# A change to a kernel

A Trainium2 kernel in raw Bass. Each change is traced through the code before it is run; then its result is given, and at the end why.

## The inputs

From the reference program:

~~~python
D_MODEL = 1024
BATCH = 1
SEQ = 1024
DEPTH = 1
DEC_BATCH = 8
DEC_SEQ = 1
PAST_LEN = 2048
PAGE_SIZE = 128
MIX_WIDTH = D_MODEL
MLA_WIDTH = D_MODEL // 2
GLA_WIDTH = MIX_WIDTH - MLA_WIDTH
MLA_HEADS = 4
MLA_V = MLA_WIDTH // MLA_HEADS
MLA_NOPE = 128
MLA_ROPE = 64
Q_RANK = (3 * D_MODEL) // 8
KV_RANK = D_MODEL // 4
MLA_SCALE = (MLA_NOPE + MLA_ROPE) ** -0.5
ROPE_THETA = 10000.0
Q_BLOCK = 128
GLA_HEADS = 4
GLA_DV = GLA_WIDTH // GLA_HEADS
GLA_DK = GLA_DV // 2
GATE_RANK = 16
GATE_TAU = 16.0
GLA_CHUNK = 64
D_FF = 4 * D_MODEL
ALPHA = (2.0 * DEPTH) ** 0.25
BETA = (8.0 * DEPTH) ** -0.25
EPS = 1e-5
IN_SIZES = (Q_RANK, KV_RANK, MLA_ROPE, GLA_HEADS * GLA_DK, GLA_HEADS * GLA_DK,
            GLA_WIDTH, GATE_RANK, GLA_WIDTH)
IN_COLS = sum(IN_SIZES)
kernel_name = 'hymba_mla_gla_deepnorm_decode_step'
_drawn_inputs = setup_inputs
def setup_inputs(seed: int = 0) -> dict:
    key = jax.random.key(seed)
    ks = jax.random.split(key, 24)
    n_pages = PAST_LEN // PAGE_SIZE
    n_used = DEC_BATCH * n_pages
    n_phys = n_used + n_used // 4
    nrm = jax.random.normal
    f32 = jnp.float32
    L = DEPTH
    page_table = jax.random.permutation(ks[5], n_phys)[:n_used].reshape(DEC_BATCH, n_pages).astype(jnp.int32)
    return {
        'x_prompt': nrm(ks[0], (BATCH, SEQ, D_MODEL), f32),
        'x_sample': nrm(ks[1], (DEC_BATCH, DEC_SEQ, D_MODEL), f32),
        'cache_ckv': nrm(ks[2], (L, n_phys, PAGE_SIZE, KV_RANK), f32),
        'cache_krope': nrm(ks[3], (L, n_phys, PAGE_SIZE, MLA_ROPE), f32),
        'state_gla': 0.5 * nrm(ks[4], (L, DEC_BATCH, GLA_HEADS, GLA_DK, GLA_DV), f32),
        'page_table': page_table,
        'w_in': nrm(ks[6], (L, D_MODEL, IN_COLS), f32) * D_MODEL ** -0.5,
        'mla_q_norm': 1.0 + 0.02 * nrm(ks[7], (L, Q_RANK), f32),
        'mla_w_uq': nrm(ks[8], (L, Q_RANK, MLA_HEADS * (MLA_NOPE + MLA_ROPE)), f32) * Q_RANK ** -0.5,
        'mla_kv_norm': 1.0 + 0.02 * nrm(ks[9], (L, KV_RANK), f32),
        'mla_w_uk': nrm(ks[10], (L, KV_RANK, MLA_HEADS, MLA_NOPE), f32) * KV_RANK ** -0.5,
        'mla_w_uv': nrm(ks[11], (L, KV_RANK, MLA_HEADS, MLA_V), f32) * (BETA * KV_RANK ** -0.5),
        'gla_w_gate2': nrm(ks[12], (L, GATE_RANK, GLA_HEADS * GLA_DK), f32) * GATE_RANK ** -0.5,
        'gla_b_gate': 0.1 * nrm(ks[13], (L, GLA_HEADS * GLA_DK), f32),
        'gla_norm': 1.0 + 0.02 * nrm(ks[14], (L, GLA_DV), f32),
        'w_out': nrm(ks[15], (L, MIX_WIDTH, D_MODEL), f32) * (BETA * MIX_WIDTH ** -0.5),
        'ln1_g': 1.0 + 0.02 * nrm(ks[16], (L, D_MODEL), f32),
        'ln1_b': 0.02 * nrm(ks[17], (L, D_MODEL), f32),
        'mlp_w1': nrm(ks[18], (L, D_MODEL, D_FF), f32) * (BETA * D_MODEL ** -0.5),
        'mlp_w2': nrm(ks[19], (L, D_FF, D_MODEL), f32) * (BETA * D_FF ** -0.5),
        'ln2_g': 1.0 + 0.02 * nrm(ks[20], (L, D_MODEL), f32),
        'ln2_b': 0.02 * nrm(ks[21], (L, D_MODEL), f32),
    }
def setup_inputs(seed=0):
    import zlib
    import numpy as np
    out = dict(_drawn_inputs(seed))
    spreads = {}
    factors = {'cache_ckv': 7.721,
     'cache_krope': 8.0,
     'mla_q_norm': 8.0,
     'mla_w_uk': 2.968,
     'gla_norm': 25.905,
     'ln1_g': 7.692,
     'ln1_b': 7.842,
     'ln2_g': 8.718,
     'ln2_b': 8.11}
    for name, (base, spread) in spreads.items():
        noise = np.random.default_rng([zlib.crc32(name.encode()), seed]).standard_normal(out[name].shape)
        drawn = base * np.exp(spread * noise) if base else spread * noise
        out[name] = __import__('jax').numpy.asarray(drawn.astype(out[name].dtype))
    for name, factor in factors.items():
        out[name] = (out[name] * factor).astype(out[name].dtype)
    return out
~~~

## The kernel

This version passes the check below. Parts that the changes do not touch are left out, as marked.

~~~python
from contextlib import ExitStack
import concourse.bass as bass
from concourse import mybir
ALU = mybir.AluOpType
ACT = mybir.ActivationFunctionType
AX = mybir.AxisListType
F32 = mybir.dt.float32
F32R = mybir.dt.float32r
U32 = mybir.dt.uint32
I32 = mybir.dt.int32
P = 128
D = 1024
TP, NB = 1024, 8
T = TP + NB
BLK = T // 3
KD = D // P
TT = TP // P + 1
QR, KVR, ROPE, NOPE = 384, 256, 64, 128
HEADS, DK, DV, GR = 4, 64, 128, 16
CH = 64
NCH = TP // CH
PAST, PAGE = 2048, 128
PAGES = PAST // PAGE
# ... lines 24 to 35 left out
ROW_CQ, ROW_CKV, ROW_KR, ROW_GQ, ROW_GK, ROW_GV, ROW_GG = 0, 3, 5, 6, 8, 10, 14
# ... lines 37 to 47 left out
CONST_W = _at
def tok(t):
    return (t * P, P) if t < TP // P else (TP, NB)
def hymba_step(nc, a, out, scratch, zs, hvs, w2s):
    with ExitStack() as ctx:
        def sem(name):
            return ctx.enter_context(nc.semaphore(name))
        def sb(at, name, shape, dt=F32):
            assert at % 8 == 0, name
            with nc.sbuf_tensor(name + "_below", [P, at], F32):
                with nc.sbuf_tensor(name, shape, dt) as t:
                    return t
# ... lines 60 to 63 left out
        PERSIST = 8 + CONST_W + 40 + NB * PAGES
        mixT = sb(PERSIST, "mixT", [P, KD, T])
        AREA = PERSIST + KD * T
# ... lines 67 to 91 left out
            def wait(self, eng, key):
                eng.wait_ge(self.full_sem, self.full0 + self.at[key] + 1)
# ... lines 94 to 114 left out
        at = AREA
        xTh = sb(at, "xTh", [P, KD, T], F32R); at += KD * T
        xTl = sb(at, "xTl", [P, KD, T], F32R); at += KD * T
        xraw = sb(PERSIST, "x_T_raw", [P, KD, T])
# ... lines 119 to 152 left out
        GLA_IN = AREA + 28352
# ... lines 154 to 161 left out
        o_all = sb(PERSIST, "o_units", [P, NU, KVR])
        qb = sb(PERSIST + NU * KVR, "q_blocks", [P, NB, 4, 3, 32])
        pex = sb(PERSIST + 7168, "p_decode", [P, 2, PG * 32])
        pet = sb(PERSIST + 7680, "p_decode_T", [P, 2, PG, 32])
# ... lines 166 to 197 left out
        def load_pages(eng, u, dst, lo, done):
# ... lines 199 to 201 left out
            for j, page in enumerate(regs):
                src = a["pages"][bass.ds(page, 1)].rearrange("o p c -> (o p) c")[:, lo:lo + dst.shape[-1]]
                eng.dma_start(dst[:, u % 2, j, :], src).then_inc(done[u % 2], 16)
# ... lines 205 to 289 left out
        def act_project(act):
# ... lines 291 to 297 left out
            for m in range(ROW_GG):
# ... lines 299 to 303 left out
                if m <= ROW_KR:
                    dst = dcq[:, m, :] if m < ROW_CKV else dck[:, m - ROW_CKV, :] if m < ROW_KR else dkr[0:ROPE, :]
                    act.activation(dst, psum[0:min(M, ROPE) if m == ROW_KR else P, 3 * (m % 2) + 2, BLK - NB:BLK], ACT.Copy).then_inc(dc_done, 1)
# ... lines 307 to 521 left out
        def dve_decode(dve, p):
# ... lines 523 to 647 left out
            if p == UV_AT:
                key = ("uv",)
                gb.wait(dve, key)
                gb.free(dve.tensor_copy(mixT[:, 0:4, TP:T], gb.of(key)[:, 0:32].rearrange("p (h b) -> p h b", h=HEADS)), key)
# ... lines 652 to 693 left out
        kz = [mixT[0:NB, 1 + 2 * r, 0:TP].rearrange("p (b c) -> p b c", b=4) for r in range(2)]
        state = [mixT[:, 2 * r, 0:TP].rearrange("p (b f v) -> p b f v", b=4, f=2) for r in range(2)]
# ... lines 696 to 722 left out
        def sp_gla_v(sp, t):
            if t == 0:
                stored(sp, ROW_GG - 1), stored(sp, ROW_GG - 2)
                sp.dma_start(gs[:], scratch[ROW_GQ:ROW_GG, :, TP:T].rearrange("m p t -> p m t")).then_inc(gs_loaded, 16)
# ... lines 727 to 1049 left out
            o = gout[:, t0:t1].rearrange("p t (h v) -> p (t h) v", h=4)
            ins = dve.tensor_tensor(o, o, grs[:, 4 * t0:4 * t1].unsqueeze(2).broadcast_to([P, 4 * (t1 - t0), DV]), ALU.mult)
            if t1 in (NORM_A, 8):
                ins.then_inc(gon_done, 1)
        def gated(dve, t):
            key = ("gT", t)
            c = slice(t * P, (t + 1) * P)
            gb.wait(dve, key)
            if t == 0:
                dve.wait_ge(silu_done, 1)
                dve.wait_ge(proj_out, NT)
            gb.free(dve.scalar_tensor_tensor(mixT[:, 4:8, c], gb.of(key).rearrange("p (h c) -> p h c", h=4), cols[:, GN:GN + 1],
                                             mixT[:, 4:8, c], ALU.mult, ALU.mult), key)
        def dve_gla(dve):
            for s in range(SLOTS, SLOTS + 3):
                dve_slot(dve, s)
            dve_rstd_rms(dve, 0)
            dve.sem_inc(rk_done, 1)
            lo_of(dve, "wr"), lo_of(dve, "cq0")
            for s in range(SLOTS + 3, SLOTS + 6):
                dve_slot(dve, s)
            lo_of(dve, "cq1"), lo_of(dve, "cq2")
            gated(dve, 2), gated(dve, 3), gated(dve, 4)
            variance(dve, 1)
            dve_ckv_scaled(dve, 0), dve_ckv_scaled(dve, 1)
            rstd_gla(dve, 1)
            normed(dve, NORM_A, 8)
            dve.tensor_tensor(os_[:], os_[:], grs[:, 32:36].unsqueeze(2).broadcast_to([P, 4, DV]), ALU.mult).then_inc(osn_done, 1)
            for t in range(NORM_A, 8):
                gated(dve, t)
            gated_sample(dve)
        def gated_sample(dve):
            key = ("gTs",)
            gb.wait(dve, key)
            for f in range(2):
                g = mixT[:, 4 + 2 * f:6 + 2 * f, TP:T]
                o = gb.of(key)[:, 2 * P * f:2 * P * (f + 1)].rearrange("p (b d) -> p d b", d=32)[:, 0:2, :]
                ins = dve.scalar_tensor_tensor(g, o, cols[:, GN:GN + 1], g, ALU.mult, ALU.mult)
            gb.free(ins, key)
        def pool_gla(pool):
            dq.wait(pool, ("val", NU - 1))
            pool.memset(qt[:], 0.0).then_inc(gz_done, 1)
            pool.memset(kh[:], 0.0).then_inc(gz_done, 1)
            pool.memset(hist[:, 0], 0.0).then_inc(gz_done, 1)
            pool.memset(am[:], 0.0).then_inc(gz_done, 1)
            stored(pool, ROW_GG - 1), stored(pool, ROW_GG - 2)
            pool.memset(qd[:], 0.0).then_inc(gz_done, 1)
            pool.wait_ge(ks_done, 1)
            gb.wait(pool, ("oM",))
            for r in range(2):
                pool.tensor_tensor(kz[r], ks[:].unsqueeze(1).broadcast_to([NB, 4, 256]), ident[0:NB, 4 * r:4 * r + 4].unsqueeze(2).broadcast_to([NB, 4, 256]),
                                   ALU.mult).then_inc(kz_done, 1)
        def newton(dve, y, v, tmp):
            dlink(dve, dve.tensor_tensor(tmp, y, y, ALU.mult))
            dlink(dve, dve.scalar_tensor_tensor(tmp, tmp, -0.5, v, ALU.mult, ALU.mult))
            dlink(dve, dve.scalar_tensor_tensor(y, tmp, 1.5, y, ALU.add, ALU.mult))
        at = AREA
        cqh, cql = (sb(at + i * 3 * TP, f"cq_{n}", [P, 3, TP], F32R) for i, n in enumerate(("hi", "lo"))); at += 6 * TP
        ckh, ckl = (sb(at + i * 2 * TP, f"ckv_{n}", [P, 2, TP], F32R) for i, n in enumerate(("hi", "lo"))); at += 4 * TP
        krh, krl = (sb(at + i * TP, f"krope_{n}", [P, TP], F32R) for i, n in enumerate(("hi", "lo"))); at += 2 * TP
        qrs = sb(at, "qrope_stacked", [P, HEADS, TP], F32R)
        qrl = [sb(PERSIST + 2 * i * T, f"qrope_lo{i}", [P, TP], F32R) for i in range(2)]
        cqsq = sb(at, "cq_squares", [P, 3, TP]); at += 4 * TP
        V_AT = at
        vh, vl = (sb(at + i * 4096, f"v_{n}", [P, 8, 512], F32R) for i, n in enumerate(("hi", "lo"))); at += 8192
        LOOP_AT = at
        pth, ptl = (sb(at + i * 4096, f"pT_{n}", [P, 8, 512], F32R) for i, n in enumerate(("hi", "lo"))); at += 8192
        prow = sb(at, "p_rows", [P, 2, TP]); at += 2 * TP
        qo = [sb(at + i * TP, f"q_odd_{n}", [P, TP], F32R) for i, n in enumerate(("hi", "lo"))]; at += 2 * TP
        knh, knl = (sb(at + i * TP, f"kn_{n}", [P, TP], F32R) for i, n in enumerate(("hi", "lo"))); at += 2 * TP
# ... lines 1120 to 1125 stand in the diff
        stat = sb(at, "softmax_stats", [P, 4, 8]); at += 32
        rvar, rstdc, rtmp = (sb(at + 16 * i, n, [P, 2, 8]) for i, n in enumerate(("rms_var", "rms_rstd", "rms_tmp"))); at += 48
        rqs, nrqs = (sb(at + 8 * i, n, [P, 8]) for i, n in enumerate(("q_scale", "q_scale_negative"))); at += 16
        assert at <= 53200
        cqraw = sb(V_AT + 128, "cq_raw", [P, 3, TP])
        krd, krs = (sb(V_AT + 128 + n * TP, name, [P, TP]) for n, name in ((4, "krope_twice"), (5, "krope_swapped")))
        assert V_AT + 128 + 6 * TP <= STAGE_AT
        at = STAGE_AT + 2 * T
        assert V_AT + 8 * TP <= at
        ckraw = sb(at + T, "ckv_raw", [P, 2, TP]); at += T + 2 * TP
        wrraw = sb(at, "wqrope_raw", [P, 2, 3, P]); at += 768
        wrh, wrl = (sb(at + i * 768, f"wqrope_{n}", [P, 2, 3, P], F32R) for i, n in enumerate(("hi", "lo"))); at += 1536
        assert at <= GLA_IN + 16 * P
        xr = sb(GLA_IN + 16 * P, "q_rope_in", [P, 2, TP])
        ntmp = sb(GLA_IN + 16 * P + 2 * TP, "rope_tmp", [P, TP])
        cksq = [mixT[:, 1 + 2 * r, 0:TP] for r in range(2)]
        rope = [mixT[:, 1 + 2 * r, 0:TP] for r in range(2)]
        M_TASKS = [("bc", 0), ("bc", 1)]
        for pr in range(2):
            M_TASKS += [("qr", pr, 0), ("qr", pr, 1)] + [("nq",)] * pr + [("qs", pr, 0), ("qs", pr, 1)]
        M_TASKS += [("v", t) for t in range(8)]
        mb = Banks("mla_setup_bank", list(range(6)), M_TASKS)
        cq_loaded, ck_loaded = sem("mla_cq_loaded"), sem("mla_ckv_loaded")
        kr_loaded, KR_BASE, rope_loaded, ROPE_BASE, wr_loaded, WR_BASE = gr_loaded, 48, s_const, 32, duq_loaded, 32
        cksq_done, cqsq_done, cqsum_done, rv_done, rr_done, rk_done, rq_done = (sem("mla_" + n) for n in (
            "ckv_squares", "cq_squares", "cq_squares_summed", "rms_var", "rms_root", "rstd_k", "rstd_q"))
        mh_done, ml_done, cks_done, rows_stored, dnew_stored = (sem("mla_" + n) for n in ("hi", "lo", "ckv_scaled", "latent_stored", "new_latent_stored"))
        qs_stacked, QS_BASE = dnew_stored, 32
        kr_done, qx_done, qrope_done = sem("krope_done"), sem("qrope_in"), sem("qrope_done")
        C2 = [slice(b * 512, b * 512 + 512) for b in range(2)]
        SPLITS = ["wr", "cq0", "cq1", "cq2", "ck0", "ck1", "uv", "q0", "kr", "q1"] + [f"v{t}" for t in range(8)]
        def split_parts(name):
            if name == "wr":
                return wrh[:], wrl[:], wrraw[:], None
            if name == "uv":
                return wuvh[:], wuvl[:], uvd[:], None
            if name[:2] == "ck":
                k = int(name[2])
                return ckh[:, k], ckl[:, k], ckraw[:, k], None
            if name[:2] == "cq":
                k = int(name[2])
                return cqh[:, k], cql[:, k], cqraw[:, k], cols[:, QN + k:QN + k + 1]
            if name == "kr":
                return krh[:], krl[:], krd[:], None
            if name[0] == "q":
                i = int(name[1])
                return qrs[:, 2 * i], qrl[i][:], xr[:, i], None
            t = int(name[1])
            return vh[:, t], vl[:, t], mb.of(("v", t)), None
        def hi_of(act, name):
            h, _, s, g = split_parts(name)
            if name in ("q0", "q1"):
                i, hh = int(name[1]), half(1)
                act.activation(qrs[hh, 2 * i + 1], xr[hh, i], ACT.Copy)
            if g is None:
                act.activation(h, s, ACT.Copy).then_inc(mh_done, 1)
            else:
                act.activation(h, s, ACT.Copy, scale=g).then_inc(mh_done, 1)
        def lo_of(dve, name):
            h, l, s, g = split_parts(name)
            dve.wait_ge(mh_done, SPLITS.index(name) + 1)
            if g is None:
                ins = dve.tensor_tensor(l, s, h.bitcast(F32), ALU.subtract)
            else:
                ins = dve.scalar_tensor_tensor(l, s, g, h.bitcast(F32), ALU.mult, ALU.subtract)
            if name[0] == "v":
                mb.free(ins, ("v", int(name[1])))
            else:
                ins.then_inc(ml_done, 1)
        def split(eng, name):
            eng.wait_ge(ml_done, SPLITS.index(name) + 1)
        def passes(pe, o, pairs, stop=True, start=True):
            n = 3 * len(pairs)
            for i, (w, x) in enumerate((w, x) for (wh, wl), (xh, xl) in pairs for w, x in ((wh, xh), (wh, xl), (wl, xh))):
                mm = pe.matmul(o, w, x, start=(start and i == 0), stop=(stop and i == n - 1))
            return mm
# ... lines 1202 to 1205 left out
        def sp_ckv_in(sp):
            gb.read(sp, ("uv",))
            sp.wait_ge(dnew_stored, 32)
            sp.dma_start(ckraw[:], scratch[ROW_CKV:ROW_CKV + 2, :, 0:TP].rearrange("m p t -> p m t")).then_inc(ck_loaded, 16)
        def sp_heads_in(sp):
            sp.wait_ge(winl_done, NT)
            sp.wait_ge(proj_mm, NT - 1)
            sp.dma_start(cqraw[:], scratch[ROW_CQ:ROW_CQ + 3, :, 0:TP].rearrange("m p t -> p m t")).then_inc(cq_loaded, 16)
            for i in range(2):
                sp.dma_start(krd[ROPE * i:ROPE * i + ROPE, :], scratch[ROW_KR, 0:ROPE, 0:TP]).then_inc(kr_loaded, 16)
# ... lines 1216 to 1224 left out
            for i in range(2):
                sp.dma_start(rope[i], r[:, i, 0:TP]).then_inc(rope_loaded, 16)
        def sp_mla_in(sp):
            sp.wait_ge(proj_mm, NT)
            for i in range(2):
                for j in range(2):
                    sp.dma_start(krs[ROPE * i + 32 * j:ROPE * i + 32 * j + 32, :],
                                 scratch[ROW_KR, 32 * (1 - j):32 * (1 - j) + 32, 0:TP]).then_inc(kr_loaded, 16)
# ... lines 1233 to 1237 left out
            for i in range(2):
                if i:
                    sp.wait_ge(qs_stacked, QS_BASE + 32)
                split(sp, f"q{i}")
                sp.dma_start(qrs[half(0), 2 * i + 1].bitcast(F32), qrl[i][half(1), :].bitcast(F32)).then_inc(qs_stacked, 16)
                sp.dma_start(qrs[half(1), 2 * i].bitcast(F32), qrl[i][half(0), :].bitcast(F32)).then_inc(qs_stacked, 16)
# ... lines 1244 to 1255 left out
        def pe_rope_in(pe, pr):
            for b in range(2):
                mb.begin(pe, ("qr", pr, b))
                mb.full(passes(pe, mb.of(("qr", pr, b)), [((wrh[:, pr, k], wrl[:, pr, k]), (cqh[:, k, C2[b]], cql[:, k, C2[b]])) for k in range(3)]))
        def pe_rope_swap(pe, pr):
            for b in range(2):
                mb.begin(pe, ("qs", pr, b))
                pe.wait_ge(qx_done, 2 * pr + b + 1)
                mb.full(pe.matmul(mb.of(("qs", pr, b)), const("swap"), xr[:, pr, C2[b]], start=True, stop=True))
        def pe_mla_in(pe):
            pe.wait_ge(proj_out, NT)
            pe.wait_ge(rk_done, 1)
            for b in range(2):
                mb.begin(pe, ("bc", b))
                for j in range(4):
                    t = 4 * b + j
                    mm = pe.matmul(mb.of(("bc", b))[:, j * P:(j + 1) * P], rstdc[:, 0, t:t + 1].broadcast_to([P, P]), ident, start=True, stop=True)
                mb.full(mm)
            split(pe, "cq2")
            pe_rope_in(pe, 0)
            for t in range(NORM_A, 8):
                pe_gla_task(pe, ("gT", t))
            pe_gla_task(pe, ("gTs",))
            pe_rope_swap(pe, 0)
            pe_rope_in(pe, 1)
            mb.begin(pe, ("nq",))
            pe.wait_ge(cqsum_done, 2)
            mb.full(pe_norm_sums(pe, mb.of(("nq",)), cqsq[:, 0]))
            pe_rope_swap(pe, 1)
            gb.read(pe, ("gT", 7)), gb.read(pe, ("gTs",))
            split(pe, "ck1")
            pe_qk(pe, -1)
            split(pe, "uv")
            for t in range(8):
                mb.begin(pe, ("v", t))
                c = slice(t * P, (t + 1) * P)
                mb.full(passes(pe, mb.of(("v", t)), [((ckh[:, k, c], ckl[:, k, c]), (wuvh[:, k], wuvl[:, k])) for k in range(2)]))
        def act_root_rms(act, i):
            act.wait_ge(rv_done, i + 1)
            act.activation(rstdc[:, i, :], rvar[:, i, :], ACT.Abs_reciprocal_sqrt).then_inc(rr_done, 1)
        def act_mla_in(act):
            for k in range(2):
                act.wait_ge(cks_done, k + 1)
                hi_of(act, f"ck{k}")
            for k in range(3):
                act.activation(cqsq[:, k], cqraw[:, k], ACT.Square).then_inc(cqsq_done, 1)
            for b in range(2):
                rope_evacuate(act, 0, b)
            head_hi(act, 0)
            gb.wait(act, ("gT", 7))
            hi_of(act, "uv")
            for b in range(2):
                rope_evacuate(act, 1, b)
            act.wait_ge(qrope_done, 1)
            mb.wait(act, ("nq",))
            hi_of(act, "q0")
            act_root_rms(act, 1)
            act.wait_ge(gst_stored, 80)
            act_head_part(act, ("q", 0, 0))
            act_head_part(act, ("q", 0, 1))
            act.wait_ge(kr_done, 1)
            hi_of(act, "kr")
            act_head_part(act, ("k", 0, 0))
            act_head_part(act, ("k", 0, 1))
            act.wait_ge(qrope_done, 2)
            hi_of(act, "q1")
            act.wait_ge(rows_stored, 32)
            for t in range(8):
                mb.wait(act, ("v", t))
                hi_of(act, f"v{t}")
        def rope_evacuate(act, pr, b):
            mb.wait(act, ("qr", pr, b))
            mb.free(act.activation(xr[:, pr, C2[b]], mb.of(("qr", pr, b)), ACT.Copy), ("qr", pr, b))
            mb.read(act, ("qr", pr, b))
            act.sem_inc(qx_done, 1)
        def head_hi(act, h):
            act.wait_ge(wh_loaded, 32 * (h + 1))
            if h >= 1:
                wk.wait(act, ("k", h - 1, 1))
            act.activation(wqh[:], wqraw[:], ACT.Copy).then_inc(wh_hi, 1)
        def head_lo(dve, h):
            dve.wait_ge(wh_hi, h + 1)
            dve.tensor_tensor(wql[:], wqraw[:], wqh[:].bitcast(F32), ALU.subtract).then_inc(wh_lo, 1)
        def dve_var_rms(dve, i, bank, key, n):
            bank.wait(dve, key)
            bank.free(dve.tensor_scalar(rvar[:, i, :], bank.of(key)[:, 0:8], 1.0 / n, EPS, ALU.mult, ALU.add), key)
            bank.read(dve, key)
            dve.sem_inc(rv_done, 1)
        def dve_rstd_rms(dve, i):
            dve.wait_ge(rr_done, i + 1)
            newton(dve, rstdc[:, i], rvar[:, i], rtmp[:, i])
            newton(dve, rstdc[:, i], rvar[:, i], rtmp[:, i])
        def dve_ckv_scaled(dve, k):
            for b in range(2):
                mb.wait(dve, ("bc", b))
                ins = dve.scalar_tensor_tensor(ckraw[:, k, C2[b]], ckraw[:, k, C2[b]], cols[:, KVN + k:KVN + k + 1], mb.of(("bc", b)), ALU.mult, ALU.mult)
                if k == 1:
                    mb.free(ins, ("bc", b))
            if k == 0:
                ins.then_inc(cks_done, 1)
            else:
                mb.read(dve, ("bc", 1))
                dve.sem_inc(cks_done, 1)
        def dve_rope(dve, pr):
            for b in range(2):
                o, c = xr[:, pr, C2[b]], C2[b]
                mb.wait(dve, ("qs", pr, b))
                dve.tensor_tensor(o, o, rope[0][:, c], ALU.mult)
                mb.free(dve.tensor_tensor(ntmp[:, c], mb.of(("qs", pr, b)), rope[1][:, c], ALU.mult), ("qs", pr, b))
                mb.read(dve, ("qs", pr, b))
                ins = dve.tensor_tensor(o, o, ntmp[:, c], ALU.add)
            ins.then_inc(qrope_done, 1)
        def dve_krope(dve):
            dve.wait_ge(kr_loaded, KR_BASE + 96)
            dve.wait_ge(rope_loaded, ROPE_BASE + 32)
            dve.tensor_tensor(krd[:], krd[:], rope[0], ALU.mult)
            dlink(dve, dve.tensor_tensor(krs[:], krs[:], rope[1], ALU.mult))
            dve.tensor_tensor(krd[:], krd[:], krs[:], ALU.add).then_inc(kr_done, 1)
        def dve_mla_in(dve):
            dve.wait_ge(cqsq_done, 3)
            for k in (1, 2):
                ins = dve.tensor_tensor(cqsq[:, 0], cqsq[:, 0], cqsq[:, k], ALU.add)
                ins.then_inc(cqsum_done, 1)
                dve.wait_ge(cqsum_done, k)
            dve.wait_ge(rope_loaded, ROPE_BASE + 32)
            dve_rope(dve, 0)
            head_lo(dve, 0)
            lo_of(dve, "ck0"), lo_of(dve, "ck1")
            dve_var_rms(dve, 1, mb, ("nq",), 3 * P)
            lo_of(dve, "uv")
            dve_krope(dve)
            dve.wait_ge(gst_stored, 80)
            dve_head_part(dve, ("q", 0, 0))
            dve_head_part(dve, ("q", 0, 1))
            dve_rope(dve, 1)
            dve_head_part(dve, ("k", 0, 0))
            dve_head_part(dve, ("k", 0, 1))
            lo_of(dve, "q0")
            lo_of(dve, "kr")
            dve_rstd_rms(dve, 1)
            dve.tensor_scalar(rqs[:], rstdc[:, 1, :], SCALE, None, ALU.mult)
            dve.tensor_scalar(nrqs[:], rstdc[:, 1, :], -SCALE, None, ALU.mult).then_inc(rq_done, 1)
            dve.wait_ge(rq_done, 1)
            lo_of(dve, "q1")
            for t in range(8):
                lo_of(dve, f"v{t}")
        UNITS = 8 * HEADS
        def qk_tasks(v):
            if v == -1:
                return [("q", 0, b) for b in range(2)] + [("k", 0, b) for b in range(2)]
# ... lines 1406 to 1412 stand in the diff
                W_TASKS += qk_tasks(-1)
            if v >= 3 and (v - 3) % 4 == 3:
                W_TASKS += [("pv", (v - 3) // 8, (v - 3) % 8 // 4)]
            W_TASKS += qk_tasks(v)
        wk = Banks("head_bank", [6, 7], W_TASKS)
        tp = Banks("pT_bank", [4, 5], [(u, g) for u in range(UNITS) for g in range(1 + (u % 8 >= 4))])
        sc_full, nb_done, ex_done, pn_done, wk_hi, tp_hi = (sem(n) for n in (
            "scores_full", "softmax_bias", "softmax_exp", "p_normed", "head_hi_part", "pT_hi_part"))
        HI = [k for k in W_TASKS if k[0] != "pv"]
        def sc_view(u):
            i = u % 8
            w = max((i + 1) * P, 256)
            nb = 1 if w <= 512 else 2
            return psum[:, 2 * (u % 2):2 * (u % 2) + nb, 0:w // nb], nb, w // nb
        def sc_used(u):
            s, nb, w = sc_view(u)
            return s[:, :, 0:P] if u % 8 == 0 else s
        def blocks(u, g):
            return range(4 * g, min(4 * g + 4, u % 8 + 1))
        def pe_qk(pe, v):
            for kind, h, b in qk_tasks(v):
                key = (kind, h, b)
                pe.wait_ge(wh_lo, h + 1)
                wk.begin(pe, key)
                if kind == "q":
                    wk.full(passes(pe, wk.of(key), [((wqh[:, k], wql[:, k]), (cqh[:, k, C2[b]], cql[:, k, C2[b]])) for k in range(3)]))
                else:
# ... lines 1440 to 1451 stand in the diff
                act_head_part(act, key)
        def dve_qk(dve, v):
            for key in qk_tasks(v):
                dve_head_part(dve, key)
        def pe_mla(pe):
            def scores(v):
                h, i = v // 8, v % 8
                if i == 0:
                    wk.read(pe, ("k", h, 1))
                    wk.read(pe, ("k", h, 0))
                    wk.read(pe, ("q", h, 1)), wk.read(pe, ("q", h, 0))
                    if h == 0:
                        split(pe, "kr")
                        mb.read(pe, ("v", 7)), mb.read(pe, ("v", 6))
                    if h < 2:
                        pe.wait_ge(qs_stacked, QS_BASE + 32 * (h + 1))
                if v >= 2:
                    pe.wait_ge(ex_done, v - 1)
                s, nb, w = sc_view(v)
# ... lines 1471 to 1477 stand in the diff
            def values(u):
                h, hf = u // 8, u % 8 // 4
                key = ("pv", h, hf)
                tp.read(pe, (u, len(range(1 + (u % 8 >= 4))) - 1))
                if hf:
                    tp.read(pe, (u, 0))
                wk.begin(pe, key)
                for j in range(4 * hf + 4):
                    q0 = max(0, j - 4 * hf) * P
                    for n, (vv, pp) in enumerate(((vh, pth), (vh, ptl), (vl, pth))):
                        mm = pe.matmul(wk.of(key)[:, q0:512], vv[:, j, HEAD[h] * P:(HEAD[h] + 1) * P], pp[:, j, q0:512],
                                       start=(j == 0 and n == 0), stop=(j == 4 * hf + 3 and n == 2))
                wk.full(mm)
            def idle_end(n):
                key = ("pv", HEADS - 1, 1)
                wk.begin(pe, key)
                for _ in range(n):
                    pe.matmul(wk.of(key), knh[:, 0:P], knh[:, 0:512], start=True, stop=True)
            def probabilities_T(u):
                pe.wait_ge(pn_done, u + 1)
                for g in range(1 + (u % 8 >= 4)):
                    tp.begin(pe, (u, g))
                    for j in blocks(u, g):
# ... lines 1501 to 1508 stand in the diff
                if 0 <= v - 2 < UNITS:
# ... lines 1510 to 1517 stand in the diff
            return t[:, b[0]:b[-1] + 1, (u % 4) * P:(u % 4 + 1) * P]
        def tp_cols(u, g):
            return tp.of((u, g))[:, 0:len(blocks(u, g)) * P].rearrange("p (j c) -> p j c", c=P)
        def act_mla(act):
            def probabilities_hi(u):
                for g in range(1 + (u % 8 >= 4)):
                    tp.wait(act, (u, g))
                    act.activation(pt_cols(pth, u, g), tp_cols(u, g), ACT.Copy).then_inc(tp_hi, 1)
            for v in range(UNITS + 2):
                exp_first = v % 4 == 2
                if v >= 2 and not exp_first:
                    probabilities_hi(v - 2)
                if v < UNITS:
                    act.wait_ge(nb_done, v + 1)
                    if v >= 2 and exp_first:
                        tp.wait(act, (v - 2, 1 if (v - 2) % 8 >= 4 else 0))
                    s = sc_used(v)
                    act.activation(prow[:, v % 2, 0:(v % 8 + 1) * P].rearrange("p (n w) -> p n w", n=s.shape[1]), s, ACT.Exp,
                                   scale=rqs[:, v % 8:v % 8 + 1], bias=stat[:, v % 4, 1:2], accum_out=stat[:, v % 4, 2:3]).then_inc(ex_done, 1)
                if exp_first:
                    if v >= 6:
# ... lines 1539 to 1546 stand in the diff
            for v in range(UNITS + 3):
                if v < UNITS:
                    s, nb, w = sc_view(v)
                    i = v % 8
                    dve.wait_ge(sc_full, v + 1)
                    diag = s[:, 0, 0:P] if i == 0 else s[:, nb - 1, w - P:w]
                    dlink(dve, dve.tensor_tensor(diag, diag, const("causal"), ALU.add))
                    dlink(dve, dve.tensor_reduce(stat[:, v % 4, 0:1], sc_used(v), AX.XY, ALU.max))
                    dve.tensor_scalar(stat[:, v % 4, 1:2], stat[:, v % 4, 0:1], nrqs[:, i:i + 1], None, ALU.mult).then_inc(nb_done, 1)
                u = v - 1
                if 0 <= u < UNITS:
                    dve.wait_ge(ex_done, u + 1)
# ... lines 1559 to 1566 stand in the diff
                    wk.free(dve.tensor_copy(mixT[:, HEAD[h], hf * 512:hf * 512 + 512], wk.of(key)), key)
                u = v - 2
                if 0 <= u < UNITS:
                    for g in range(1 + (u % 8 >= 4)):
# ... lines 1571 to 1578 stand in the diff
            for h in range(1, HEADS):
# ... lines 1580 to 1585 stand in the diff
        NBK = 4
        BW, TH = T // 4, T // 2
        C4 = [slice(b * BW, (b + 1) * BW) for b in range(NBK)]
        XHALF = [slice(0, 4), slice(4, 8)]
        woraw = sb(AREA, "wout_raw", [P, WO_SLOTS, D])
        wohl = sb(AREA + WO_SLOTS * D, "wout_split", [P, KD, 2, D], F32R)
        wojunk = sb(AREA + WO_SLOTS * D, "wout_sum_out", [P, KD, 2, D])
        assert WO_SLOTS * D + len(WO_EARLY) * 2 * D <= 10 * TP
        MIX_AT = AREA + WO_SLOTS * D + KD * 2 * D
        mixs = [[sb(MIX_AT + s * 2 * KD * BW + i * KD * BW, f"mix_{s}_{n}", [P, KD, BW], F32R) for i, n in enumerate(("hi", "lo"))]
                for s in range(2)]
        zT = sb(PERSIST, "z_T", [P, KD, T])
        ln_at = 8 + CONST_COLS["swap"][0]
        xmean = sb(ln_at, "x_mean", [P, BW])
        qsum = sb(ln_at + BW + 6, "ln_square_sum", [P, BW])
        rstd = sb(ln_at + 2 * BW + 12, "ln_rstd", [P, BW])
        wosum = sb(ln_at + T, "wout_row_means", [P, KD])
        assert T + KD <= CONST_COLS["sel4"][0] - CONST_COLS["swap"][0]
        RING_AT = AREA + 28880
        sq1 = sb(RING_AT + 4096, "z_squares", [P, KD, BW])
        XV_AT = dict(t2=4112, t3=8240, t1=12368, t4=16496, b22=20624, b11=35208, b21=39336)
        xvh, xvl = ({v: sb(AREA + at_v + i * 4 * TH, f"x_{v}_{n}", [P, 4, TH], F32R) for v, at_v in XV_AT.items()}
                    for i, n in enumerate(("hi", "lo")))
        w1in = [sb(AREA + i * 2048, f"w1_raw{i}", [P, 4, 512]) for i in range(2)]
        w1early = [sb(AREA + XV_AT["t4"] + i * 1024, f"w1_raw_early{i}", [P, 2, 512]) for i in range(2)]
        u1h = sb(AREA + 24752, "first_products", [P, 4, 2, TH])
        u23 = sb(ln_at, "product_sums", [P, 2, TH])
        w1vh, w1vl = (sb(RING_AT + i * 512, f"w1_variant_{n}", [P, 4608], F32R) for i, n in enumerate(("hi", "lo")))
        ws0, ws1 = (sb(RING_AT + 5120 + i * 512, f"w1_sums{i}", [P, 512]) for i in range(2))
        assert RING_AT + 6144 <= AREA + XV_AT["b11"]
        assert MIX_AT + 4 * KD * BW <= RING_AT
        xr_loaded, XR_BASE = [cq_loaded, ck_loaded, gs_loaded, x_loaded[2]], [16] * 4
        wo_loaded = win_loaded + x_loaded[0:2]
        WO_BASE = [16 * (NT // 2)] * 2 + [16] * 2
        y_stored = sem("y_stored")
        wo_hi, wo_lo, mx_hi, mx_lo, wo_mm, z_done = (sem(n) for n in (
            "wout_hi_done", "wout_lo_done", "mix_hi_done", "mix_lo_done", "wout_multiplied", "z_done"))
        xm_loaded, xc_done, lnsq_done, qsum_done, var_mm, v_done, r_done, t_done = (sem("ln1_" + n) for n in (
            "x_means_loaded", "x_centred", "squared", "squares_summed", "var_multiplied", "var_done", "rsqrt_done", "scaled"))
        aff_done, xv_hi, xv_lo, xt_done = (sem(n) for n in ("x1_affine", "x_variant_hi", "x_variant_lo", "x_variant_summed"))
        zs_stored, zb_loaded, w1early_loaded, ONE_IN = x_loaded[3], x_loaded[4], x_loaded[5], 16
        st_loaded, PAGES_IN = kp_loaded, 16 * PG * NU // 2
        hvb_stored, HVB_IN, hva_done, HVA_IN = (duv_loaded, gst_loaded), (16 * 1, 16 * 4), gr_ones, 1
        hv_stored, GLA_ROWS_IN = gv_loaded, 16 * 4
        w2_loaded, W2L_IN = (gqk_loaded[0], xm_stored), (16 * 4, 16)
        w2s_stored, W2S_IN = (gqk_loaded[1], pt_loaded), (16 * 4, 16)
        VAR_BANK = psum[:, 7, 0:BW]
        BOTH_1 = [("b11", 0), ("b21", 0), ("b11", 1), ("b21", 1)]
        XV_HI = {v: i + 1 for i, v in enumerate(BOTH_1 + [("b22", 0), ("t1", 0), ("t3", 0), ("t2", 0), ("t1", 1),
                                                         ("t2", 1), ("b22", 1), ("t3", 1), ("t4", 0), ("t4", 1)])}
        XV_LO = {v: i + 1 for i, v in enumerate(BOTH_1 + [("b22", 0), ("t1", 0), ("t2", 0), ("t1", 1), ("t2", 1),
                                                         ("t3", 0), ("t3", 1), ("t4", 0), ("t4", 1), ("b22", 1)])}
        XT = {v: i + 1 for i, v in enumerate([("t1", 0), ("t3", 0), ("t2", 0), ("t1", 1), ("t2", 1), ("t3", 1), ("t4", 0), ("t4", 1)])}
        def xv_cols(s):
            return slice(s * BW, (s + 1) * BW)
        def xv_source(v, s):
            h = 1 if v in ("b21", "b22", "t4") else 0
            return zT[:, XHALF[h], C4[2 + s if v in ("b22", "t3") else s]]
        def mix_ready(b):
            return KD + b if b else KD
        def load_wo(sp, i):
            k = K_ORDER[i]
            sp.dma_start(woraw[:, i % WO_SLOTS, :], a["w_out"][0, k * P:(k + 1) * P, :]).then_inc(wo_loaded[i % WO_SLOTS], 16)
        def load_w1(sp, n):
            sp.dma_start(w1in[n % 2][:], a["w1"][n]).then_inc(st_loaded[n % 2], 16)
        def sp_out(sp):
            for i in range(WO_SLOTS, KD):
                sp.wait_ge(wo_lo, i - WO_SLOTS + 1)
                load_wo(sp, i)
            xT = a["x_T"].rearrange("(k p) t -> p k t", p=P)
            def load_residual(b):
# ... lines 1657 to 1701 left out
        def pe_out(pe):
            for k in range(KD):
                pe.wait_ge(mx_lo, k + 1)
                pe.wait_ge(wo_lo, k + 1)
                for m in range(7):
                    if k == 0 and m == 6:
                        wk.read(pe, ("pv", HEADS - 1, 1)), wk.read(pe, ("pv", HEADS - 1, 0))
# ... lines 1709 to 1730 left out
        def act_out(act):
            def mix_hi(b):
                act.activation(mixs[b % 2][0][:], mixT[:, :, C4[b]], ACT.Copy).then_inc(mx_hi, 1)
            wk.wait(act, ("pv", HEADS - 1, 1))
            mh = mixs[0][0]
            for i, k in enumerate(K_ORDER):
                if i == 4:
                    wk.read(act, ("pv", HEADS - 1, 1)), wk.read(act, ("pv", HEADS - 1, 0))
# ... lines 1739 to 1823 left out
        def dve_out(dve):
            wk.read(dve, ("pv", HEADS - 1, 1)), wk.read(dve, ("pv", HEADS - 1, 0))
# ... lines 1826 to 1975 left out
        hv = sb(PERSIST, "hid_variants", [P, 14, TH])
        w2low = sb(PERSIST + 7224, "w2_left_half", [P, 2, 512])
        w2up = sb(AREA + 25272, "w2_right_half", [P, 2, 512])
        w2three = sb(AREA + 26304, "w2_odd_three", [P, 3, 512])
        w2fourth = sb(AREA + 28368, "w2_odd_fourth", [P, 512])
# ... lines 1981 to 2331 left out
        VR_AT = [AREA + 35208, AREA + 4112, AREA + 12368]
        vhh, vhl, vwh, vwl = ([sb(at_r + off, f"step_{n}{i}", [P, w], F32R) for i, at_r in enumerate(VR_AT)]
                              for n, off, w in (("hid_hi", 0, 4 * TH), ("hid_lo", 4 * TH, 4 * TH), ("w2_hi", 8 * TH, 2048), ("w2_lo", 8 * TH + 2048, 2048)))
        STAGE = [AREA, PERSIST + 4 * T + 8]
        stw = [sb(at_s, f"step_w2_raw{i}", [P, 2048]) for i, at_s in enumerate(STAGE)]
        sth = [sb(at_s + 2048, f"step_hid_raw{i}", [P, 4 * TH]) for i, at_s in enumerate(STAGE)]
        FIRST = [PERSIST + 4 * T, AREA, AREA + 2056]
        stw0 = [sb(at_s, f"step_w2_first{i}", [P, 1024]) for i, at_s in enumerate(FIRST)]
        sth0 = [sb(at_s + 1024, f"step_hid_first{i}", [P, 2 * TH]) for i, at_s in enumerate(FIRST)]
        assert STAGE[1] + 4112 <= PERSIST + KD * T and 4 * T + 1024 + T <= 7224
# ... lines 2342 to 2348 left out
        acc = sb(AREA + 20624, "y_sums", [P, 28, TH])
# ... lines 2350 to 2487 left out
        wmean = sb(PERSIST + 4 * T, "w2_row_means", [P, 8])
        w2c = sb(STAGE[0], "last_w2_raw", [P, 2, 2, 2, 512])
        wcjunk = sb(STAGE[1], "last_w2_sum_out", [P, NC, 2, 512])
        hch, hcl = (sb(VR_AT[0] + i * NC * T, f"last_hid_{n}", [P, NC, T], F32R) for i, n in enumerate(("hi", "lo")))
        wch, wcl = (sb(VR_AT[2] + i * NC * D, f"last_w2_{n}", [P, 2, 2, 2, 512], F32R) for i, n in enumerate(("hi", "lo")))
        squares = sb(VR_AT[1], "y_squares", [P, KD, T])
        YSTAT_AT = AREA + 20624 + 24 * TH
# ... lines 2495 to 2720 left out
def _tables():
# ... lines 2722 to 2742 left out
    pos = np.concatenate([np.arange(TP), np.full(NB, PAST)]).astype(np.float32)
# ... lines 2744 to 2747 left out
_OUTS = dict(
    y_T=(D, T), ckv_T=(KVR, TP), krope_T=(ROPE, TP), gla_prompt=(1, 1, HEADS, DK, DV),
    ckv_sT=(KVR, NB), krope_sT=(ROPE, NB), gla_sample=(1, NB, HEADS, DK, DV))
def kernel(x_prompt, x_sample, cache_ckv, cache_krope, state_gla, page_table, w_in, mla_q_norm, mla_w_uq,
# ... lines 2752 to 2763 left out
    cols[:, 38], cols[:, 39] = rope[:, TP], rope[:, T + TP]
# ... lines 2765 to 2800 left out
    return (np.ascontiguousarray(y[None, :TP]), np.ascontiguousarray(y[TP:, None]), ckv, krope, got["gla_prompt"],
            ckv_s, krope_s, got["gla_sample"])
~~~

## The check

Each version is built for the chip and then run in the instruction-level simulator with its race detector on. The run must end, and the outputs must be finite and agree with the reference within bounds. A version can fail by a data race, a semaphore race, a deadlock, NaN or inf, wrong values, a read of memory that it has not written, or a refusal by the build. The simulator fills memory that was never written with NaN and refuses most reads of bytes that still belong to an earlier tile.

## Change 1, to the kernel above

~~~diff
--- before.py
+++ after.py
@@ -1120,6 +1120,10 @@
         wuvh, wuvl = (sb(at + i * 1024, f"wuv_{n}", [P, 2, 512], F32R) for i, n in enumerate(("hi", "lo")))
         qe = [sb(at + i * TP, f"q_even_{n}", [P, TP], F32R) for i, n in enumerate(("hi", "lo"))]; at += 2 * TP
         qh, ql = (qo[0], qe[0]), (qo[1], qe[1])
+        kn1h, kn3h = (sb(PERSIST + 2 * i * T, n, [P, TP], F32R) for i, n in enumerate(("kn_second_hi", "kn_last_hi")))
+        kn1l = sb(PERSIST + 2 * T, "kn_second_lo", [P, TP], F32R)
+        kn3l = sb(AREA + 3 * TP, "kn_last_lo", [P, TP], F32R)
+        kn_hi, kn_lo = (knh, kn1h, knh, kn3h), (knl, kn1l, knl, kn3l)
         at = GLA_IN + PAGE_RING + T + 256 + TT * 256
         wqh, wql = (sb(at + i * 640, f"whead_{n}", [P, 5, P], F32R) for i, n in enumerate(("hi", "lo"))); at += 1280
         wqraw = sb(at, "whead_raw", [P, 5, P]); at += 640
@@ -1406,7 +1410,9 @@
             h, i = v // 8 + 1, v % 8
             if h >= HEADS:
                 return []
-            return [("q", h, i // 2 - 1)] if i in (2, 4) else [("k", h, b) for b in range(2)] if i == 7 else []
+            i -= 2 if h == 1 else 0
+            return [(("q", "k")[i // 2], h, i % 2)] if 0 <= i < 4 else []
+        HEAD_AT = {1: 1, 6: 2, 13: 3}
         W_TASKS = []
         for v in range(UNITS + 3):
             if v == 0:
@@ -1440,12 +1446,16 @@
                     wk.full(passes(pe, wk.of(key), [((wqh[:, 3 + k], wql[:, 3 + k]), (ckh[:, k, C2[b]], ckl[:, k, C2[b]])) for k in range(2)]))
         def act_head_part(act, key):
             wk.wait(act, key)
-            dst = qh[key[1] % 2] if key[0] == "q" else knh
+            dst = qh[key[1] % 2] if key[0] == "q" else kn_hi[key[1]]
+            if key == ("k", 1, 0):
+                act.wait_ge(qs_stacked, QS_BASE + 64)
             act.activation(dst[:, C2[key[2]]], wk.of(key), ACT.Copy).then_inc(wk_hi, 1)
         def dve_head_part(dve, key):
             h, c = key[1], C2[key[2]]
             dve.wait_ge(wk_hi, HI.index(key) + 1)
-            hi, lo = (qh[h % 2], ql[h % 2]) if key[0] == "q" else (knh, knl)
+            hi, lo = (qh[h % 2], ql[h % 2]) if key[0] == "q" else (kn_hi[h], kn_lo[h])
+            if key == ("k", 1, 0):
+                dve.wait_ge(qs_stacked, QS_BASE + 64)
             wk.free(dve.tensor_tensor(lo[:, c], wk.of(key), hi[:, c].bitcast(F32), ALU.subtract), key)
         def act_qk(act, v):
             for key in qk_tasks(v):
@@ -1471,7 +1481,7 @@
                 qc = slice(i * P, (i + 1) * P)
                 for p in range(nb):
                     kc = slice(p * w, (p + 1) * w)
-                    passes(pe, s[:, p, :], [((qh[h % 2][:, qc], ql[h % 2][:, qc]), (knh[:, kc], knl[:, kc]))], stop=False)
+                    passes(pe, s[:, p, :], [((qh[h % 2][:, qc], ql[h % 2][:, qc]), (kn_hi[h][:, kc], kn_lo[h][:, kc]))], stop=False)
                     pe.matmul(s[:, p, :], qrs[:, HEAD[h], qc], krh[:, kc], start=False, stop=False)
                     mm = pe.matmul(s[:, p, :], qrs[:, HEAD[h], qc], krl[:, kc], start=False, stop=True)
                 mm.then_inc(sc_full, 1)
@@ -1501,8 +1511,7 @@
                         mm = pe.transpose(tp.of((u, g))[:, (j % 4) * P:(j % 4 + 1) * P], prow[:, u % 2, j * P:(j + 1) * P], ident)
                     tp.full(mm)
             for v in range(UNITS + 3):
-                late = v % 8 == 0 and 0 < v < UNITS
-                if v < UNITS and not late:
+                if v < UNITS:
                     scores(v)
                 if v >= UNITS:
                     idle_end((10, 2, 4)[v - UNITS])
@@ -1510,8 +1519,6 @@
                     probabilities_T(v - 2)
                 if v >= 3 and (v - 3) % 4 == 3:
                     values(v - 3)
-                if late:
-                    scores(v)
                 pe_qk(pe, v)
         def pt_cols(t, u, g):
             b = blocks(u, g)
@@ -1539,8 +1546,8 @@
                         wk.wait(act, ("pv", (v - 3) // 8, (v - 3) % 8 // 4))
                     probabilities_hi(v - 2)
                 act_qk(act, v)
-                if v % 8 == 1 and v // 8 + 1 < HEADS:
-                    head_hi(act, v // 8 + 1)
+                if v in HEAD_AT:
+                    head_hi(act, HEAD_AT[v])
                 if v in WO_EARLY:
                     wout_hi(act, WO_EARLY.index(v))
         def dve_mla(dve):
@@ -1559,8 +1566,8 @@
                     dlink(dve, dve.reciprocal(stat[:, u % 4, 3:4], stat[:, u % 4, 2:3]))
                     c = slice(0, (u % 8 + 1) * P)
                     dve.tensor_scalar(prow[:, u % 2, c], prow[:, u % 2, c], stat[:, u % 4, 3:4], None, ALU.mult).then_inc(pn_done, 1)
-                u = v - 3
-                if u >= 0 and u % 4 == 3:
+                u = v - 3 if v != 32 else 27
+                if u >= 0 and u % 4 == 3 and v != 30:
                     h, hf = u // 8, u % 8 // 4
                     key = ("pv", h, hf)
                     wk.wait(dve, key)
@@ -1571,8 +1578,8 @@
                         dve.wait_ge(tp_hi, tp.at[(u, g)] + 1)
                         tp.free(dve.tensor_tensor(pt_cols(ptl, u, g), tp_cols(u, g), pt_cols(pth, u, g).bitcast(F32), ALU.subtract), (u, g))
                 dve_qk(dve, v)
-                if v % 8 == 1 and v // 8 + 1 < HEADS:
-                    head_lo(dve, v // 8 + 1)
+                if v in HEAD_AT:
+                    head_lo(dve, HEAD_AT[v])
                 if v in WO_EARLY:
                     wout_lo(dve, WO_EARLY.index(v))
         def sp_mla(sp):
@@ -1580,6 +1587,8 @@
                 load_head(sp, h)
             wk.wait(sp, ("k", HEADS - 1, 1))
             for i in range(WO_SLOTS):
+                if i == 3:
+                    sp.wait_ge(sc_full, UNITS)
                 load_wo(sp, i)
         WO_SLOTS, WO_EARLY = 4, (26, 28, 30)
         K_ORDER = [4, 5, 6, 7, *HEAD]
~~~

### Trace

1. Hunks in order.
- H1: new tiles. `kn1h` at PERSIST and `kn3h` at PERSIST+2T, `kn1l` at PERSIST+2T, `kn3l` at AREA+3·TP, each [P,1024] F32R. Heads 0 and 2 keep `knh/knl`.
- H2: `qk_tasks` gives q0,q1,k0,k1 of head h at i=0..3 (head 1 at i=2..5). `HEAD_AT={1:1,6:2,13:3}`. This reorders `W_TASKS` on banks 6,7.
- H3: ACT and DVE head parts write `kn_hi[h]/kn_lo[h]`, with a wait `qs_stacked >= 96` at ("k",1,0).
- H4: `scores` reads the per-head k tiles.
- H5/H6: `late` removed; scores(v) is always first on PE.
- H7, H9: `head_hi/head_lo` at v=1,6,13.
- H8: DVE evacuation of ("pv",3,0) moves from v=30 to v=32.
- H10: SP waits `sc_full >= 32` before `load_wo(sp,3)`.

2. Addresses, with T=1032. PERSIST+2iT is `mixT[:,2i]`. So `kn1h` aliases `mixT[:,0,0:1024]` and `qrl[0]`. `kn1l` and `kn3h` both alias `mixT[:,2,0:1024]` and `qrl[1]`. `kn3l` occupies AREA+3072..4096, which is `cql` k=0 (`cql` starts at AREA+3·TP) and `woraw` slot 3. All four have 1024 columns, so the decode columns TP:T stay untouched. Total space does not grow.

3. New task schedule. Head 1: v=2,3 q; v=4,5 k. Head 2: v=8,9 q; v=10,11 k. Head 3: v=16,17 q; v=18,19 k. pv tasks: (0,0) v=6, (0,1) v=10, (1,0) v=14, (1,1) v=18, (2,0) v=22, (2,1) v=26, (3,0) v=30, (3,1) v=34. Inside one v the pv task precedes the qk task, on all three engines.

4. Does q(h) overwrite a q buffer still being read? q(2) at v=8 writes parity 0, read by scores 0..7. ACT writes after `wk.wait`, which follows PE's q(2,0) matmuls, issued after scores(8). The Trainium skill, PSUM — Partial Sum Buffer, states that matmuls start and complete in program order, so scores 0..7 are done. q(3) at v=16 against scores 8..15 is the same chain. k(2) at v=10 into `knh` against scores 0..7 closes the same way.

5. Does `kn1h/kn1l` clobber `qrl`? The readers are SP's four DMAs, each +16 from base 32, giving 96 = QS_BASE+64. Both ACT and DVE wait for exactly that value before k(1,0). SP waits for 64 before i=1, and 96 is the full count, so it means all four landed. Later k(1,1) writes follow on the same queues, which closes this.

6. Do pv evacuations hit these aliases? DVE writes `mixT[:, HEAD[h], hf*512:...]`. `kn1*` in slots 0 and 2 is live from v=4 to scores(15). pv(0,·) is written at v=6 and 10, and pv(1,0) at v=14. So HEAD[0] and HEAD[1] must avoid slots 0 and 2. `kn3h` in slot 2 is live from v=18 to scores(31), while pv(2,·) is written at v=22 and 26, so HEAD[2] must not be 2. The definition of `HEAD` is left out. The order [1,3,0,2] satisfies all of these, and H8 treats pv(3,·) as the slot 2 writer. With it, slot 0 is written at v=22, after PE values(19), which follows scores(15) on PE.

7. `kn3h` over `kn1l`. ACT writes k(3,0) at v=18 after PE's k(3,0) task, which is after scores(15). The write-after-write against DVE's `kn1l` is ordered: DVE freed k(1,·), and PE ran `wk.read(pe,("k",1,·))` in scores(8).

8. pv(3,0) into slot 2 against scores(31). DVE at v=32 has passed `dve.wait_ge(sc_full, 32)` at v=31, so the reads are complete. With v=32, u=27, 27%4=3, h=3, hf=0. v=30 is skipped. v=34 gives u=31. All eight evacuations remain.

9. Does the delayed free deadlock? The list ends ..., k(3,1), pv(2,0), pv(2,1), pv(3,0), pv(3,1), alternating banks, and the free order is unchanged. `idle_end` at v=32 does `wk.begin(pv(3,1))`, which needs pv(2,1) freed at DVE v=26. Nothing on PE needs pv(3,0)'s bank afterwards until `pe_out` reads it. ACT's `wk.wait(act,("pv",...))` waits on full, not free. DVE at v=32 needs full of pv(3,0), given at PE v=30.

10. Bank cycles in the middle. Order: k00,k01,q10,q11,k10,k11,pv00,q20,q21,pv01,k20,k21,pv10,q30,q31,pv11,k30,k31. PE q10 at v=2 needs `wh_lo>=2`, from DVE v=1, which needs ACT v=1 `head_hi(1)`. That needs k(0,1) full, done in setup. PE pv00 at v=6 needs k10 freed at DVE v=4, after ACT v=4 and PE v=4. Each begin needs a task two back, freed at an earlier or equal v whose PE part is already issued. Example: k20 at v=10 needs q21, freed at v=9. scores(8) reads k(1,·), freed by v=5. scores(24) reads k(3,·), freed by v=19. The `qs_stacked` wait depends on `lo_of("q1")` in setup. No cycle forms.

11. Head weights. `head_hi(2)` at ACT v=6 waits `wk.wait(("k",1,1))`, full at PE v=5, so `wqh` is no longer read. DVE's earlier read of `wqh` in `head_lo(1)` precedes PE's `wh_lo>=2` wait. `head_lo(2)` overwrites `wql` after `wh_hi>=3`, inheriting that order. `head_hi(3)` at v=13 waits k(2,1), full at v=11. PE waits `wh_lo>=4` at v=16. The waits in `load_head` are left out.

12. `kn3l` over `cql` k=0. The last PE readers of `cql` are q(3,0) at v=16 and q(3,1) at v=17. DVE writes k(3,0) lo after `wk_hi`, after ACT's wait on k(3,0) full at v=18. PE order covers both readers.

13. `woraw` loads. SP waits k(3,1) full, now at v=19 instead of v=23. Slots 0..2 cover AREA..+3072, `cqh`, last read by q(3,1). Slot 3 covers `kn3l`; the new `sc_full >= 32` wait follows the last `scores` read. DVE's write of `kn3l` is ordered through `wk.read` in scores(24).

14. Early `wohl` writes. They start at AREA+4096, past the end of `kn3l`, and reach 4096+3·2048=10240 = 10·TP, covering `cql` k=1,2 and `ckh/ckl`. Their last readers end at v=19, and ACT at v=26 has waited on later PE work. `wout_hi` at v=26,28,30 uses slots 0..2 only, since `WO_EARLY` has three entries, so none needs the delayed slot 3 load. Slot 3 loads after PE v=31; `sp_out` follows on SP.

15. Removal of `late`. It took no wait with it; scores(v) keeps `ex_done >= v-1` for the score banks. scores(8) now precedes probabilities_T(6). ACT exp(6) waits `tp.wait` for (4,1), full at PE v=6, and so is reachable. This is the pattern of any non-late v.

16. Operands. The new tiles are F32R SBUF, written by ACT Copy and DVE subtract in both C2 halves before `scores` reads them under the same names. After pv(3,·), slot 2 is rewritten in both halves under `mixT` before `act_out` reads.

17. Weighing. No printed line gives an unordered access, a wait cycle or a stale read. The riskiest new access is DVE's write of pv(3,0) over `kn3h`, closed by `dve.wait_ge(sc_full, v + 1)` at v=31. Next is the slot 3 load over `kn3l`, closed by `sp.wait_ge(sc_full, UNITS)`. The residual risk lies in the unprinted `HEAD` order and `load_head`. The forecast is a pass.

Verdict before the run: it passes the check (chance of passing: 77 in 100).

### Result

The version passed the check. It also gave the right result on a Trainium2 chip.

## Why change 1 passed

A near version read memory that it had not written, or went out of bounds:

~~~text
RuntimeError: Attempt to read data for sbuf tensor cq_lo (id: 155) accessed memory that's potentially conflicting with
  - kn_last_lo (line 58, 
~~~

From that version to this one:

~~~diff
--- before.py
+++ after.py
@@ -1336,5 +1336,5 @@
             act.wait_ge(wh_loaded, 32 * (h + 1))
             if h >= 1:
-                wk.wait(act, ("k", h - 1, 1)), wk.wait(act, ("q", h - 1, 1))
+                wk.wait(act, ("k", h - 1, 1))
             act.activation(wqh[:], wqraw[:], ACT.Copy).then_inc(wh_hi, 1)
         def head_lo(dve, h):
@@ -1412,5 +1412,5 @@
                 return []
             i -= 2 if h == 1 else 0
-            return [(("k", "q")[i // 2], h, i % 2)] if 0 <= i < 4 else []
+            return [(("q", "k")[i // 2], h, i % 2)] if 0 <= i < 4 else []
         HEAD_AT = {1: 1, 6: 2, 13: 3}
         W_TASKS = []
@@ -1586,5 +1586,5 @@
             for h in range(1, HEADS):
                 load_head(sp, h)
-            wk.wait(sp, ("k", HEADS - 1, 1)), wk.wait(sp, ("q", HEADS - 1, 1))
+            wk.wait(sp, ("k", HEADS - 1, 1))
             for i in range(WO_SLOTS):
                 if i == 3:
~~~

The tightest place is `kn3l = sb(AREA + 3 * TP, ...)`. It covers AREA+3072..4096, which is `cql[:, 0]`, since `cq_lo` starts at AREA+3·TP. The rule, from the code and the message: once DVE writes `kn_last_lo`, no q projection may still read `cql`.

The line that keeps this is `("q", "k")[i // 2]` in `qk_tasks`. Head 3 runs its q tasks at v=16,17 and its k tasks at v=18,19. DVE writes `kn_lo[3]` after `wk_hi`, which follows ACT's `wk.wait` on ("k",3,0). That task's matmuls come after both q tasks on PE. The Trainium skill, PSUM — Partial Sum Buffer, states that matmuls start and complete in program order, so both readers of `cql` have finished.

The near version has `("k", "q")[i // 2]`. There ("k",3,0) runs at v=16 and DVE writes `kn3l[:, 0:512]`. ("q",3,0) at v=18 comes on PE after ("pv",1,1), the task two places after ("k",3,0) in `W_TASKS`, which waits for this very write to free the bank. ("q",3,0) then reads `cql[:, 0, C2[0]]`, the same bytes. The message names the pair `cq_lo` and `kn_last_lo`; it does not print the reading instruction, and ("q",3,0) holds the first read of `cql` after that write. On a chip, head 3's q projection would take key residues as the low part of its k=0 input (not run).

The passing kernel before the change kept k only in `knh/knl`, so `cql` had no such alias.

The trace in hindsight. Step 12 decided it: it put the last readers of `cql` at v=16,17 and the first `kn3l` write behind ("k",3,0) at v=18, the order whose reversal fails in the near version. Step 17 ranked the pv(3,0) write and the slot 3 load above this alias. Step 6 rested on a guess for the left-out `HEAD`, and steps 8 and 16 built on it; step 11 rested on the left-out `load_head`, and steps 9 and 10 on the left-out methods of `Banks`. The pass, with the right result on the chip, settles that the real `HEAD` order and the `load_head` waits fit the new schedule; it does not print the order itself.

To carry over. When a change places a new tile on the bytes of a live input and also reorders tasks, list the last reader of the old tile and the first writer of the new one by loop step. Confirm that a wait chain puts the write after that reader.
